# Moving the RMS-norm row sums and the index-key transpose from TensorE (ones matrix, identity) to DMA transposes of 16-bit planes

A Trainium2 kernel in raw Bass, reviewed for correctness before it was run.

## The reference

~~~python
import math
import jax, jax.numpy as jnp
from jax import lax
import numpy as np
D_MODEL = 2048
BATCH = 1
SEQ = 256
DEPTH = 1
CHUNK = 64
D_MIX = D_MODEL
HEAD_DIM = 128
D_A = D_MIX // 2
D_B = D_MIX - D_A
H_A = D_A // HEAD_DIM
H_B = D_B // HEAD_DIM
LEFT_CHUNKS = 8
BAND = (LEFT_CHUNKS + 1) * CHUNK
MAX_REL = 128
IDX_H = 16
IDX_D = 64
TOPK_MAX = 256
Q_BLOCK = 128
EPS = 1e-6
SPLIT_SIZES = [D_A, D_A, D_A, D_A, D_B, D_B, D_B, D_B, IDX_H * IDX_D, IDX_D, IDX_H]
D_IN = sum(SPLIT_SIZES)
kernel_name = "hybrid_chunked_relpos_dsa_block"
def rms_norm(x, g):
    xf = x.astype(jnp.float32)
    y = xf * lax.rsqrt(jnp.mean(xf * xf, axis=-1, keepdims=True) + EPS)
    return (y * g.astype(jnp.float32)).astype(x.dtype)
def alibi_slopes(n_heads):
    return jnp.asarray([2.0 ** (-8.0 * (h + 1) / n_heads) for h in range(n_heads)], dtype=jnp.float32)
def chunked_relpos_attention(q, k, v, rel_bias):
    B, T, H, Dh = q.shape
    nc = T // CHUNK
    pad = LEFT_CHUNKS * CHUNK
    qc = q.reshape(B, nc, CHUNK, H, Dh)
    kp = jnp.pad(k, ((0, 0), (pad, 0), (0, 0), (0, 0)))
    vp = jnp.pad(v, ((0, 0), (pad, 0), (0, 0), (0, 0)))
    band = jnp.arange(nc)[:, None] * CHUNK + jnp.arange(BAND)[None, :]
    kb = kp[:, band]
    vb = vp[:, band]
    key_pos = band - pad
    q_pos = jnp.arange(T).reshape(nc, CHUNK)
    valid = key_pos >= 0
    rel = jnp.clip(q_pos[:, :, None] - key_pos[:, None, :], -MAX_REL, MAX_REL) + MAX_REL
    bias = rel_bias.astype(jnp.float32)[:, rel]
    s = jnp.einsum('bcqhd,bckhd->bhcqk', qc, kb).astype(jnp.float32) * (Dh ** -0.5) + bias[None]
    s = jnp.where(valid[None, None, :, None, :], s, -jnp.inf)
    p = jax.nn.softmax(s, axis=-1).astype(v.dtype)
    o = jnp.einsum('bhcqk,bckhd->bcqhd', p, vb)
    return o.reshape(B, T, H, Dh)
def dsa_sparse_attention(q, k, v, q_idx, k_idx, w_idx, slopes):
    B, T, H, Dh = q.shape
    top = min(TOPK_MAX, T // 4)
    nb = T // Q_BLOCK
    key_chunk = jnp.arange(T) // CHUNK
    idx_scale = (IDX_H ** -0.5) * (IDX_D ** -0.5)
    gather = jax.vmap(lambda arr, ii: arr[ii])
    def block(i):
        start = i * Q_BLOCK
        qb = lax.dynamic_slice_in_dim(q, start, Q_BLOCK, axis=1)
        qib = lax.dynamic_slice_in_dim(q_idx, start, Q_BLOCK, axis=1)
        wib = lax.dynamic_slice_in_dim(w_idx, start, Q_BLOCK, axis=1)
        q_pos = start + jnp.arange(Q_BLOCK)
        logits = jnp.einsum('bqhd,bsd->bqhs', qib, k_idx).astype(jnp.float32)
        score = jnp.einsum('bqh,bqhs->bqs', wib.astype(jnp.float32) * idx_scale, jax.nn.relu(logits))
        admissible = key_chunk[None, :] <= (q_pos // CHUNK)[:, None]
        score = jnp.where(admissible[None], score, -jnp.inf)
        sel_score, sel = lax.top_k(score, top)
        sel_valid = jnp.isfinite(sel_score)
        kg = gather(k, sel)
        vg = gather(v, sel)
        s = jnp.einsum('bqhd,bqjhd->bhqj', qb, kg).astype(jnp.float32) * (Dh ** -0.5)
        dist = jnp.abs(q_pos[None, :, None] - sel).astype(jnp.float32)
        s = s - slopes[None, :, None, None] * dist[:, None]
        s = jnp.where(sel_valid[:, None], s, -jnp.inf)
        p = jax.nn.softmax(s, axis=-1).astype(v.dtype)
        return jnp.einsum('bhqj,bqjhd->bqhd', p, vg)
    out = lax.map(block, jnp.arange(nb))
    return jnp.transpose(out, (1, 0, 2, 3, 4)).reshape(B, T, H, Dh)
def setup_inputs(seed: int = 0) -> dict:
    key = jax.random.key(seed)
    kx, kg, kin, krb, kout, kf = jax.random.split(key, 6)
    x = jax.random.normal(kx, (BATCH, SEQ, D_MODEL), jnp.float32)
    norm_gain = 1.0 + 0.01 * jax.random.normal(kg, (DEPTH, D_MODEL), jnp.float32)
    w_in = jax.random.normal(kin, (DEPTH, D_MODEL, D_IN), jnp.float32) * (D_MODEL ** -0.5)
    rel_bias = 0.5 * jax.random.normal(krb, (DEPTH, H_A, 2 * MAX_REL + 1), jnp.float32)
    w_out = jax.random.normal(kout, (DEPTH, D_MIX, D_MODEL), jnp.float32) * (D_MIX ** -0.5)
    final_gain = 1.0 + 0.01 * jax.random.normal(kf, (D_MODEL,), jnp.float32)
    return {"x": x, "norm_gain": norm_gain, "w_in": w_in, "rel_bias": rel_bias,
            "w_out": w_out, "final_gain": final_gain}
def reference(x, norm_gain, w_in, rel_bias, w_out, final_gain):
    B, T, _ = x.shape
    offsets = [int(o) for o in np.cumsum(SPLIT_SIZES)[:-1]]
    slopes = alibi_slopes(H_B)
    for l in range(DEPTH):
        h = rms_norm(x, norm_gain[l])
        proj = jnp.einsum('btd,de->bte', h, w_in[l])
        qa, ka, va, ga, qb, kb, vb, gb, qi, ki, wi = jnp.split(proj, offsets, axis=-1)
        heads = lambda t, n: t.reshape(B, T, n, HEAD_DIM)
        out_a = chunked_relpos_attention(heads(qa, H_A), heads(ka, H_A), heads(va, H_A), rel_bias[l])
        out_b = dsa_sparse_attention(heads(qb, H_B), heads(kb, H_B), heads(vb, H_B),
                                     qi.reshape(B, T, IDX_H, IDX_D), ki, wi, slopes)
        ya = out_a.reshape(B, T, D_A) * jax.nn.silu(ga)
        yb = out_b.reshape(B, T, D_B) * jax.nn.silu(gb)
        y = jnp.concatenate([ya, yb], axis=-1)
        x = x + jnp.einsum('bte,ed->btd', y, w_out[l])
    return rms_norm(x, final_gain)
_drawn_inputs = setup_inputs
def setup_inputs(seed=0):
    import zlib
    import numpy as np
    out = dict(_drawn_inputs(seed))
    spreads = {}
    factors = {}
    for name, (base, spread) in spreads.items():
        noise = np.random.default_rng([zlib.crc32(name.encode()), seed]).standard_normal(out[name].shape)
        drawn = base * np.exp(spread * noise) if base else spread * noise
        out[name] = __import__('jax').numpy.asarray(drawn.astype(out[name].dtype))
    for name, factor in factors.items():
        out[name] = (out[name] * factor).astype(out[name].dtype)
    return out
~~~

## The kernel before

This version passed the check below.

Parts that the change does not touch are left out, as marked.

~~~python
import concourse.bass as bass
from concourse import mybir
from contextlib import ExitStack
P = 128
D = 2048
T = 256
TM = T // P
KT = D // P
CB = 512
HD = 128
HEADS = 8
CHUNK = 64
MAX_REL = 128
IDX_H, IDX_D = 16, 64
TOP = 64
EPS = 1e-6
NARROW = IDX_D + IDX_H
WIDE = CB + NARROW
WIDE_STEP = 640
PART = 320
REST = WIDE - PART
V_REST = CB - PART
QT = T - CHUNK
assert TOP == CHUNK
QK_SCALE = HD ** -0.5
IDX_SCALE = IDX_H ** -0.5 * IDX_D ** -0.5
BIG = 1e30
MASKED = -1e30
NOT_ADMITTED = -1e38
TAKEN = -3e38
G_TOKENS = 4
G_WIDE, G_QI, G_INDEX, G_VB, G_VA, G_QKA, G_GATE, G_OUT, G_END = 1, 2, 3, 8, 9, 10, 14, 18, 22
ROW_VB, VA_FIRST, ROW_VA = 6, 8, 9
UK = 2
UNITS = KT // UK
RING = 4
PAIRED = 4
HALVED = 2
PLAIN, BROAD = 0, 1
STARTS = ([(kind, u) for u in range(PAIRED) for kind in (PLAIN, BROAD)] +
          [(kind, u) for kind in (PLAIN, BROAD) for u in range(PAIRED, UNITS)])
PLAIN_END = STARTS.index((PLAIN, UNITS - 1)) + 1
SQUARES = {PLAIN_END - 4: (0, 1), PLAIN_END - 3: (2, 3), PLAIN_END - 2: (4, 5), PLAIN_END - 1: (6,), PLAIN_END: (7,)}
def hybrid_block(nc, xT, x, norm_gain, w_blocks, w_narrow, rel_bias, wo_blocks, final_gain, out):
# ... lines 45 to 47 left out
    ALU = mybir.AluOpType
    ACT = mybir.ActivationFunctionType
    AX = mybir.AxisListType
    ds = bass.ds
    with ExitStack() as ctx:
        def sb(name, shape, dt=f32):
            return ctx.enter_context(nc.sbuf_tensor(name, shape, dt))
        def pb(name, shape):
            return ctx.enter_context(nc.psum_tensor(name, shape, f32))
        def sem(name):
            return ctx.enter_context(nc.semaphore(name))
# ... lines 59 to 86 left out
        top1 = sb("top1", [P, 8])
        top0 = sb("top0", [P, 8])
        carrier = sb("carrier", [P, 1])
        dist = sb("dist", [P, T])
        dist1 = sb("dist1", [P, T])
        dist0 = sb("dist0", [P, P])
        bias = sb("bias", [P, HEADS, T])
        bias_ext = sb("bias_ext", [HEADS, 3 * P])
        neg_slope = sb("neg_slope", [P, HEADS])
        ones_mat = sb("ones_mat", [P, P])
        rk = sb("rk", [P, T])
        q_rate = sb("q_rate", [P, TM])
        q_unit = sb("q_unit", [P, TM])
        idx_rate = sb("idx_rate", [P, TM])
        w_early = sb("w_early", [P, IDX_H])
        i_half = sb("i_half", [P, P])
        ones = sb("ones", [P, 1])
        probs = sb("probs", [P, 2, P + T])
        p0, p1 = probs[:, :, 0:P], probs[:, :, P:P + T]
        pT0, pT1 = probs_T[:, :, 0:T], probs_T[:, :, T:T + P]
        neg_max = sb("neg_max", [P, 2, 2])
        neg_top = sb("neg_top", [P, 2, 2])
        p_sum = sb("p_sum", [P, 2, 2])
        p_inv = sb("p_inv", [P, 2, 2])
        t_gate = sb("t_gate", [P, TM, CB])
        relu1 = t_gate[:, 0, :].rearrange("p (h t) -> p h t", h=2)
        relu0 = t_gate[:, 1, 0:2 * P].rearrange("p (h t) -> p h t", h=2)
        z = sb("z", [P, TM, CB])
        gate = z[:, :, :].rearrange("p h (f t) -> p h f t", f=2)
        ident = sb("ident", [P, P])
        gain = sb("gain", [P, KT])
        fgain = sb("fgain", [P, D])
        ssq = sb("ssq", [P, TM])
        rstd = sb("rstd", [P, TM])
        zsq = sb("zsq", [P, TM, 4])
        zpart = sb("zpart", [P, TM])
        zrstd = sb("zrstd", [P, TM])
        xT_land = qk[:, :, :].rearrange("p c t -> p (c t)").rearrange("p (k t) -> p k t", k=KT)
        acc = pb("acc", [P, 4 * CB])
# ... lines 126 to 144 left out
        cleared = sem("cleared")
        patterned = sem("patterned")
        a0_done = sem("a0_done")
        ahi_done = sem("ahi_done")
        alo_done = sem("alo_done")
        half_hi = sem("half_hi")
        half_lo = sem("half_lo")
        squared = sem("squared")
        summed = sem("summed")
        diag_step = sem("diag_step")
        ssq_made = sem("ssq_made")
        std_done = sem("std_done")
        rstd_done = sem("rstd_done")
        w_scaled = sem("w_scaled")
        kit_done = sem("kit_done")
        aux_read = [sem(f"aux{i}_read") for i in range(4)]
        v_hi_done = sem("v_hi_done")
        acc_out = [sem("acc0_out"), sem("acc1_out")]
        feat_out = sem("feat_out")
        low_out = sem("low_out")
        rated = sem("rated")
        raw_max = sem("raw_max")
        q_staged = sem("q_staged")
        qk_rest = sem("qk_rest")
# ... lines 169 to 211 left out
        vector_scaled = sem("vector_scaled")
        proj_out = sem("proj_out")
        proj_split = sem("proj_split")
        proj_turned = sem("proj_turned")
        proj_joined = sem("proj_joined")
        ext_dram = nc.dram_tensor("ext_dram", (HEADS, 3 * P), f32, kind="Internal").ap()
        AUX0_INDEX, AUX0_PAIRS = 1, 9
        AUX1_INDEX, AUX1_PAIRS = 1, 5
        N_LATE, N_GATE, N_END = 4, 8, 12
        AUX3_PAIRS = 1
        HALF = CHUNK
        def flat(t):
            return t.rearrange("p a b -> p (a b)")
        v0_hi_flat, v0_lo_flat, v1_flat = (flat(t[:, :, :]) for t in (v0_hi, v0_lo, v1))
        o_flat = o[:, :, :, :].rearrange("p b m c -> p (b m c)")
        x_square = o_flat.rearrange("p (u c) -> p u c", u=UNITS)
        x_sum = x_square[:, 0, :]
        bias_back = o_flat[:, D:2 * D].rearrange("p (h k) -> p h k", h=HEADS)
        w_hi4 = hi_slots[:, :, 0:UK * CB].rearrange("p r (k c) -> p r k c", k=2 * UK)
        w_lo4 = lo_slots[:, :, 0:UK * CB].rearrange("p r (k c) -> p r k c", k=2 * UK)
        raw_wide = raw_slots[:, :, :].rearrange("p r (k c) -> p r k c", k=UK)
        hi_wide, lo_wide = (t[:, :, :].rearrange("p r (k c) -> p r k c", k=UK) for t in (hi_slots, lo_slots))
        nhi_flat, nlo_flat = parts_hi[:, :], parts_lo[:, :]
        ki_hi, ki_both = nhi_flat[:, 0:2 * T], nhi_flat[:, 4 * T:5 * T]
        qi_twice = (nhi_flat[:, 2 * T:2 * T + 2 * QT], nlo_flat[:, 0:2 * QT])
        qi_lo = nlo_flat[:, 2 * T:2 * T + 2 * QT]
        rows = (slice(0, IDX_D), slice(IDX_D, P))
# ... lines 239 to 241 left out
        WORDS = 2 * (P + T)
        planes = flat(qiT[:, :, :]).bitcast(u16)[:, 0:2 * WORDS].rearrange("p (s n) -> p s n", s=2)
        planes_T = flat(qiT[:, :, :]).bitcast(u16)[:, 2 * WORDS:4 * WORDS].rearrange("p (s n) -> p s n", s=2)
        def halves(words):
            return flat(words[:, :, :]).bitcast(u16).rearrange("p (n s) -> p s n", s=2)
        PROJ_WORDS = 4 * T
# ... lines 248 to 265 left out
        VECTOR_PARTS = ((0, slice(0, D // 2)), (0, slice(D // 2, D)), (1, slice(0, CB)), (1, slice(CB, 2 * CB)),
                        (1, slice(2 * CB, 1408)))
        SCALAR_PART = slice(1408, D)
        V_COLUMNS = (slice(0, PART), slice(PART, CB))
        block = ctx.enter_context(nc.Block())
        @block.sync
        def _(sp):
            def load(u, src):
                sp.dma_start(w_raw[:, u % RING, :], src).then_inc(w_landed[u % RING], 16)
            def load_features(u, rows):
                half, j = u // 4, u % 4
                c = (j % 2) * CB + half * T
                sp.dma_start(w_raw[:, u % RING, :].rearrange("p (q c) -> p q c", q=4),
                             rows[:, 4 * (j // 2):4 * (j // 2) + 4, c:c + T]).then_inc(w_landed[u % RING], 16)
            def load_narrow(p, u):
                sp.dma_start(raw_wide[:, p % RING, :, CB:WIDE],
                             w_narrow[:, u * UK * NARROW:(u + 1) * UK * NARROW].rearrange("p (k c) -> p k c", k=UK)
                             ).then_inc(nw_landed[p % RING], 16)
            def load_xT(u):
                k = slice(UK * u, UK * u + UK)
                sp.dma_start(xT_land[:, k, :], xT[:, k, :]).then_inc(xT_landed[u], 16)
            for u in range(HALVED):
                for kk in range(UK):
                    c = slice(kk * CB, kk * CB + CB)
                    landed = half_landed if kk == 0 else w_landed
                    if u == 0 and kk == 1:
                        sp.dma_start(xT_land[:, 1, :], xT[:, 1, :]).then_inc(xT_landed[0], 16)
                    sp.dma_start(w_raw[:, 2 * u, c], w_blocks[VA_FIRST, u, :, c]).then_inc(landed[2 * u], 16)
                    if kk == 0:
                        load_narrow(2 * u + 1, u)
                    sp.dma_start(raw_wide[:, 2 * u + 1, kk, 0:CB],
                                 w_blocks[ROW_VB, u, :, c]).then_inc(landed[2 * u + 1], 16)
                load_xT(u + 1)
            for p, (kind, u) in enumerate(STARTS):
                if p >= 2 * HALVED:
                    sp.wait_ge(lo_done, p - RING + 1)
                    if kind == PLAIN:
                        load(p, w_blocks[VA_FIRST, u, :, :])
                        if u + 1 < UNITS:
                            load_xT(u + 1)
                    else:
                        load_narrow(p, u)
                        sp.dma_start(raw_wide[:, p % RING, :, 0:CB],
                                     w_blocks[ROW_VB, u, :, :].rearrange("p (k c) -> p k c", k=UK)
                                     ).then_inc(w_landed[p % RING], 16)
            def turn_planes(pair):
                sp.wait_ge(planes_made, pair + 1)
                sp.dma_start_transpose(flat(planes_T).rearrange("p (t q) -> p t q", q=P),
                                       flat(planes)).then_inc(planes_turned, 16)
            def feature_block(g, row):
                for u in range(UNITS):
                    sp.wait_ge(lo_done, g * UNITS + (u - RING + 1))
                    load_features(u, w_blocks[ds(row, 1), :, :, :].rearrange("o u p c -> p (o u) c"))
            def token_block(g, row, pair=None, n=None):
                for u in range(UNITS):
                    sp.wait_ge(lo_done, g * UNITS + (u - RING + 1))
                    load(u, w_blocks[ds(row, 1), u, :, :].rearrange("o p c -> (o p) c"))
                    if u == 2 and pair is not None:
                        turn_planes(pair)
                    if u == 6 and n is not None:
                        turn_projection(n)
            def turn_projection(n):
                sp.wait_ge(proj_split, n + 1)
                source, turned = proj_planes(n)
                sp.dma_start_transpose(flat(turned).rearrange("p (t q) -> p t q", q=P),
                                       flat(source)).then_inc(proj_turned, 16)
            with sp.Fori(G_QI, G_TOKENS) as g:
                feature_block(g, g - G_QI)
            for g in range(G_TOKENS, G_VA):
                token_block(g, g - G_QI if g < G_VB else ROW_VB + 1, n=g - G_TOKENS - 1 if g > G_TOKENS else None)
            token_block(G_VA, ROW_VA)
            token_block(G_QKA, G_QKA)
            for pair in range(HEADS - 1):
                g = pair + G_QKA + 1
                token_block(g, g, pair, pair + N_LATE)
            def out_unit(g, u):
                sp.wait_ge(lo_done, g * UNITS + (u - RING + 1))
                load(u, wo_blocks[ds(g - G_OUT, 1), u, :, :].rearrange("o p c -> (o p) c"))
            for u in range(UNITS):
# ... lines 345 to 350 left out
                for u in range(UNITS):
                    out_unit(g, u)
            for n, (m, c) in enumerate(VECTOR_PARTS):
                sp.wait_ge(vector_scaled, n + 1)
                sp.dma_start(out[m * P:m * P + P, c], z_gain[:, m, c]).then_inc(out_landed, 16)
            sp.wait_ge(out_landed, 16 * (len(VECTOR_PARTS) + 1))
        @block.gpsimd
        def _(pool):
            pool.dma_start(gain[:, :], norm_gain).then_inc(gain_landed, 16)
            nc.gpsimd.memset(ident[:, :], 0.0).then_inc(cleared, 1)
            nc.gpsimd.memset(ones[:, :], 1.0).then_inc(cleared, 1)
            nc.gpsimd.memset(ones_mat[:, :], 1.0).then_inc(cleared, 1)
            for h in range(HEADS):
                nc.gpsimd.memset(neg_slope[:, h:h + 1], -(2.0 ** (-8.0 * (h + 1) / HEADS))).then_inc(cleared, 1)
            pool.wait_ge(cleared, 3 + HEADS)
            nc.gpsimd.affine_select(out=ident[:, :], in_=ident[:, :], compare_op=ALU.not_equal, fill=1.0,
                                    base=0, pattern=[[-1, P]], channel_multiplier=1).then_inc(patterned, 1)
            nc.gpsimd.iota(dist[:, :], pattern=[[-1, T]], base=P, channel_multiplier=1,
                           allow_small_or_imprecise_dtypes=True).then_inc(patterned, 1)
            pool.wait_ge(xT_landed[UNITS - 1], 16)
            pool.dma_start(bias_ext[:, 0:2 * MAX_REL + 1], rel_bias).then_inc(row_landed, 16)
            pool.wait_ge(ext_ready, 1)
            pool.dma_start(ext_dram, bias_ext[:, :]).then_inc(ext_stored, 16)
            def split_q(i):
                pool.wait_ge(feat_out, i + 1)
                for h in range(2):
                    nc.gpsimd.tensor_tensor(qi_twice[h][rows[h], :], qiT[rows[h], i, :],
                                            ones[rows[h], :].broadcast_to((IDX_D, 2 * QT)),
                                            ALU.mult).then_inc(qhi_done, 1)
                for h in range(2):
                    pool.wait_ge(qhi_done, 2 * i + h + 1)
                    pool.dma_start(qi_twice[h][rows[1 - h], :], qi_twice[h][rows[h], :]).then_inc(qi_doubled, 16)
                for h in range(2):
                    nc.gpsimd.tensor_tensor(qi_lo[rows[h], :], qiT[rows[h], i, :],
                                            qi_twice[h][rows[h], :].bitcast(f32), ALU.subtract).then_inc(qnow_ready, 1)
            split_q(0)
            pool.wait_ge(ext_stored, 16)
            pool.wait_ge(summed, UNITS)
            windows = bass.AP(tensor=ext_dram.tensor, offset=ext_dram.offset + 1,
                              ap=[[1, P], [3 * P, HEADS], [1, T]])
            pool.dma_start(bias_back, windows).then_inc(bias_landed, 16)
            for i in range(1, 4):
                pool.wait_ge(iscored0, i)
                split_q(i)
            pool.dma_start(fgain[:, :], final_gain.partition_broadcast(P)).then_inc(fgain_landed, 16)
            def split_projection(n):
                pool.wait_ge(proj_out, n + 1)
                nc.gpsimd.tensor_copy(proj_planes(n)[0], halves(z)).then_inc(proj_split, 1)
                pool.wait_ge(proj_split, n + 1)
            pool.wait_ge(qnow_ready, 8)
            def join_late(n):
                pool.wait_ge(proj_turned, 16 * n + 16)
                nc.gpsimd.tensor_copy(proj_home(n), proj_planes(n)[1].rearrange("p s (c n) -> p s c n", c=2)
                                      ).then_inc(proj_joined, 1)
                pool.wait_ge(proj_joined, n + 1)
            x_rows = x_flat.rearrange("p (m d) -> p m d", m=TM)
            for n in range(N_LATE, N_END):
# ... lines 408 to 414 left out
        def _(pe):
# ... lines 416 to 489 left out
            for p, (kind, u) in enumerate(STARTS):
                if p >= 2 * HALVED:
                    a_pass = (plain_pass, broad_pass)[kind]
                    pe.wait_ge(alo_done, UK * u + UK)
                    pe.wait_ge(lo_done, p + 1)
                    for k in range(UK * u, UK * u + UK):
                        a_pass(p, k, a_hi, hi_slots)
                        a_pass(p, k, a_hi, lo_slots)
                        last = a_pass(p, k, a_lo, hi_slots, stop=(k == KT - 1))
                    last.then_inc(mm_done, 1)
                if p == PLAIN_END:
                    pe.wait_ge(cleared, 3 + HEADS)
                    pe.wait_ge(summed, UNITS)
                    nc.tensor.matmul(aux[2][:, 0:T], ones_mat[:, :], x_sum[:, 0:T], start=True,
                                     stop=True).then_inc(ssq_made, 1)
            both_out(1)
            for u in range(UNITS):
                if u == 4:
                    both_out(2)
                feature_unit(G_QI, u, CHUNK)
                if u == 5:
                    pe.wait_ge(patterned, 1)
                    pe.wait_ge(aux_read[1], 1)
                    for m in range(TM):
                        last = nc.tensor.transpose(aux[0][:, m * P:m * P + P], ki_nat[:, m, :], ident[:, :])
                    last.then_inc(kit_done, 1)
            def index_late(i, c):
                pe.wait_ge(klo_done, 1)
                pe.wait_ge(kboth_done, 1)
                pe.wait_ge(qnow_ready, 2 * i + 2)
                pe.wait_ge(qi_doubled, 32 * i + 32)
                pe.wait_ge(aux_read[0], 2 * i + (AUX0_INDEX + c))
                t1 = slice(P + c * P, P + c * P + P)
                nc.tensor.matmul(aux[0][:, :], qi_lo[:, t1], ki_hi, start=True, stop=False)
                for h in range(2):
# ... lines 525 to 527 left out
            def index_early(i):
                pe.wait_ge(aux_read[1], i + AUX1_INDEX)
                early = [t[:, 0:P] for t in (qi_lo, *qi_twice)]
                nc.tensor.matmul(aux[1][:, 0:2 * P], early[0], ki_hi.rearrange("p (h t) -> p h t", h=2)[:, :, 0:P],
# ... lines 532 to 549 left out
            for i in range(1, 4):
# ... lines 551 to 553 left out
                else:
                    pe.wait_ge(proj_out, g - G_TOKENS - 1)
                for u in range(UNITS):
                    unit(g, u)
# ... lines 558 to 562 left out
            with pe.Fori(G_VB - 1, G_VA + 1) as g:
                pe.wait_ge(proj_out, g - (G_TOKENS + 1))
                for u in range(UNITS):
                    unit(g, u)
            def score_pair(pair, k_chunk):
                pe.wait_ge(q_staged, pair + 1)
                pe.wait_ge(aux_read[0], pair + AUX0_PAIRS)
                pe.wait_ge(aux_read[1], AUX1_PAIRS)
                if pair > 0:
                    pe.wait_ge(biased, pair)
# ... lines 573 to 575 left out
                    nc.tensor.matmul(late, q_hi[:, h, :], k_hi[:, h, :], start=True, stop=False)
                    nc.tensor.matmul(late, q_hi[:, h, :], k_lo[:, h, :], start=False, stop=False)
                    nc.tensor.matmul(late, q_lo[:, h, :], k_hi[:, h, :], start=False, stop=True)
                for h in range(2):
                    last = nc.tensor.matmul(aux[1][:, h * P:h * P + P], q_early[:, h, :],
                                            flat(qk[:, ds(k_chunk, 1), h * T:h * T + P]), start=True, stop=True)
                last.then_inc(scored, 1)
            def value_pair(pair):
                pe.wait_ge(pt_lo_done, pair + 1)
                pe.wait_ge(aux_read[3], pair + AUX3_PAIRS)
                heads = [slice(2 * pair * HD + h * HD, 2 * pair * HD + (h + 1) * HD) for h in range(2)]
                for h, c in enumerate(heads):
                    nc.tensor.matmul(aux[3][:, h * T + P:h * T + T], v1_flat[:, c], pT1[:, h, :],
                                     start=(h == 0), stop=False, skip_group_check=True)
                for h, c in enumerate(heads):
                    dst = aux[3][:, h * T:h * T + T]
                    rows_hi, rows_lo = pT_hi[:, h * T:h * T + T], pT_lo[:, h * T:h * T + T]
                    nc.tensor.matmul(dst, v0_hi_flat[:, c], rows_hi, start=False, stop=False, skip_group_check=True)
                    nc.tensor.matmul(dst, v0_lo_flat[:, c], rows_hi, start=False, stop=False, skip_group_check=True)
# ... lines 595 to 635 left out
        def _(act):
# ... lines 637 to 665 left out
            for u in range(HALVED):
                for kk in range(UK):
# ... lines 668 to 673 left out
                    if k > 0:
                        a_part(k)
                    act.wait_ge(landed[2 * u], 16)
                    nc.scalar.activation(w_hi[:, 2 * u, kk, :], w_raw[:, 2 * u, kk * CB:kk * CB + CB],
                                         ACT.Copy).then_inc((half_hi, hi_done)[kk], 1)
                    if kk == 0:
                        act.wait_ge(nw_landed[2 * u + 1], 16)
                    act.wait_ge(landed[2 * u + 1], 16)
                    nc.scalar.activation(hi_wide[:, 2 * u + 1, kk, 0:WIDE], raw_wide[:, 2 * u + 1, kk, :],
                                         ACT.Copy).then_inc((half_hi, hi_done)[kk], 1)
# ... lines 684 to 690 left out
                        for k in range(UK * u, UK * u + UK):
                            a_part(k)
                        split_hi(0, p)
                    else:
                        split_hi_wide(p)
                    for v in SQUARES.get(p, ()):
                        square_x(v)
                if p == len(STARTS) - 2:
                    nc.scalar.preload_act_table(ACT.Sqrt)
            act.wait_ge(aux_read[3], 1)
            nc.scalar.activation(rstd[:, :], ssq[:, :], ACT.Sqrt).then_inc(std_done, 1)
            act.wait_ge(rstd_done, 1)
            act.wait_ge(mm_done, PLAIN_END)
            nc.scalar.activation(v0_hi_flat[:, 2 * CB:3 * CB], acc[:, 0:CB], ACT.Copy,
                                 scale=rstd[:, 0:1]).then_inc(v_hi_done, 1)
            nc.scalar.preload_act_table(ACT.Exp)
            for c in range(4):
                split_hi(G_QI, c)
            act.wait_ge(mm_done, G_WIDE * UNITS + UNITS)
            for c, src in zip(V_COLUMNS, (acc[:, 2 * CB:2 * CB + PART], aux[0][:, 0:V_REST])):
                last = nc.scalar.activation(v0_hi_flat[:, c], src, ACT.Copy, scale=rstd[:, 0:1])
            last.then_inc(v_hi_done, 1)
            for c in range(4, 8):
                split_hi(G_QI, c)
                if c == 6:
                    features_low(G_QI, 0, QT)
            split_hi(G_QI, 8)
            split_hi(G_QI, 9)
            act.wait_ge(aux_read[0], 1)
            nc.scalar.activation(ki_hi, flat(ki_bd[:, :, :]), ACT.Copy).then_inc(khi_done, 1)
            nc.scalar.activation(ki_both[rows[0], :], ki_bd[rows[0], 0, :], ACT.Copy).then_inc(kboth_done, 1)
            split_hi(G_QI, 10)
            split_hi(G_QI, 11)
            features_low(G_QI, 1, QT)
            split_hi(G_QI, 12)
            split_hi(G_QI, 13)
            def late_relu(i, c):
                act.wait_ge(iscored, 2 * i + (c + 1))
                act.wait_ge(isum_done, 2 * i + (c + 1))
                nc.scalar.activation(flat(relu1[:, :, :]), aux[0][:, :], ACT.Relu).then_inc(aux_read[0], 1)
            def early_relu(i):
                act.wait_ge(iscored0, i + 1)
                act.wait_ge(isum0_done, i + 1)
                nc.scalar.activation(flat(relu0[:, :, :]), aux[1][:, 0:2 * P], ACT.Relu).then_inc(aux_read[1], 1)
            def projection_out(g):
                act.wait_ge(mm_done, g * UNITS + UNITS)
# ... lines 737 to 910 left out
        def _(dve):
# ... lines 912 to 963 left out
            def add_square(u):
                dve.wait_ge(squared, u + 1)
                if u > 1:
                    dve.wait_ge(summed, u - 1)
                nc.vector.tensor_tensor(x_sum, x_sum, x_square[:, u, :], ALU.add).then_inc(summed, 1)
            for p, (kind, u) in enumerate(STARTS):
                if p >= 2 * HALVED:
# ... lines 971 to 974 left out
                    else:
                        split_lo_wide(p)
                    for v in SQUARES.get(p - 1, ()):
                        if v > 0:
                            add_square(v)
                    if p == PLAIN_END + 1:
                        dve.wait_ge(summed, UNITS - 1)
                        nc.vector.tensor_tensor(x_sum[:, 0:T], x_sum[:, 0:T], x_sum[:, T:2 * T],
                                                ALU.add).then_inc(summed, 1)
            nc.vector.memset(iscore1[:, :], 0.0).then_inc(isum_done, 1)
            nc.vector.memset(iscore0[:, :], 0.0).then_inc(isum0_done, 1)
            dve.wait_ge(patterned, 2)
            nc.vector.scalar_tensor_tensor(dist[:, :], dist[:, :], -1.0, dist[:, :], ALU.mult,
                                           ALU.max).then_inc(pen_step, 1)
            dve.wait_ge(ssq_made, 1)
            nc.vector.tensor_scalar(rk[:, :], aux[2][:, 0:T], 1.0 / D, EPS, ALU.mult, ALU.add).then_inc(aux_read[2], 1)
            dve.wait_ge(aux_read[2], 1)
            own = dist1[:, :].rearrange("p (m t) -> p m t", m=TM)
            nc.vector.tensor_tensor(own, rk[:, :].rearrange("p (m t) -> p m t", m=TM),
                                    ident[:, :].unsqueeze(1).broadcast_to((P, TM, P)), ALU.mult).then_inc(diag_step, 1)
            dve.wait_ge(diag_step, 1)
            nc.vector.tensor_reduce(ssq[:, :], own, AX.X, ALU.add).then_inc(aux_read[3], 1)
            dve.wait_ge(std_done, 1)
            nc.vector.reciprocal(rstd[:, :], rstd[:, :]).then_inc(rstd_done, 1)
            dve.wait_ge(rstd_done, 1)
            nc.vector.tensor_scalar(q_rate[:, :], rstd[:, :], QK_SCALE, None, ALU.mult).then_inc(rated, 1)
            nc.vector.scalar_tensor_tensor(idx_rate[:, :], rstd[:, :], IDX_SCALE, rstd[:, :], ALU.mult,
                                           ALU.mult).then_inc(rated, 1)
            dve.wait_ge(rated, 2)
            nc.vector.reciprocal(q_unit[:, :], q_rate[:, :]).then_inc(rated, 1)
            dve.wait_ge(mm_done, PLAIN_END)
            block_out(0, 1, slice(2 * CB, 3 * CB))
            dve.wait_ge(row_landed, 16)
            last_bias = bias_ext[:, 2 * MAX_REL:2 * MAX_REL + 1]
            nc.vector.tensor_copy(bias_ext[:, 2 * MAX_REL + 1:3 * P],
                                  last_bias.broadcast_to((HEADS, P - 1))).then_inc(ext_ready, 1)
            for c in range(4):
                split_lo(G_QI, c)
# ... lines 1013 to 1021 left out
                                           v0_hi_flat[:, V_COLUMNS[1]].bitcast(f32), ALU.mult, ALU.subtract)
            split_lo(G_QI, 4)
            nc.vector.tensor_scalar(w_early[:, :], aux[0][:, V_REST + IDX_D:REST], idx_rate[:, 0:1], None,
                                    ALU.mult).then_inc(w_scaled, 1)
            nc.vector.tensor_scalar(w_idx1[:, :], aux[1][:, V_REST + IDX_D:REST], idx_rate[:, 1:2], None, ALU.mult)
            for m in range(TM):
                for h in range(2):
                    last = nc.vector.tensor_scalar(ki_nat[:, m, h * IDX_D:(h + 1) * IDX_D],
                                                   aux[m][:, V_REST:V_REST + IDX_D], rstd[:, m:m + 1], None, ALU.mult)
            last.then_inc(aux_read[1], 1)
            dve.wait_ge(w_scaled, 1)
            for f in range(2):
                nc.vector.tensor_copy(w_idx0[rows[f], :, :],
                                      w_early[CHUNK:P, :].rearrange("p (i f h) -> p i f h", i=4, f=2)[:, :, f, :])
            for c in range(5, 8):
                split_lo(G_QI, c)
                if c == 6:
                    queries_out(G_QI, 0, 0)
            split_lo(G_QI, 8)
            split_lo(G_QI, 9)
            dve.wait_ge(kit_done, 1)
            dve.wait_ge(zeroed, 3)
            nc.vector.tensor_copy(ki_bd[0:IDX_D, 0, :], aux[0][0:IDX_D, 0:T])
            nc.vector.tensor_copy(ki_bd[IDX_D:P, 1, :], aux[0][IDX_D:P, 0:T]).then_inc(aux_read[0], 1)
            split_lo(G_QI, 10)
            split_lo(G_QI, 11)
            queries_out(G_QI, 1, 1)
            dve.wait_ge(khi_done, 1)
            nc.vector.tensor_tensor(ki_both[rows[1], :], ki_bd[rows[1], 1, :], ki_hi[rows[1], T:2 * T].bitcast(f32),
                                    ALU.subtract).then_inc(klo_done, 1)
            split_lo(G_QI, 12)
            split_lo(G_QI, 13)
            def split_projection(n):
                dve.wait_ge(proj_out, n + 1)
                nc.vector.tensor_copy(proj_planes(n)[0], halves(z)).then_inc(proj_split, 1)
            for i in range(4):
                g = i + G_INDEX
# ... lines 1059 to 1063 left out
                def late_sum(c):
                    dve.wait_ge(aux_read[0], 2 * i + (AUX0_INDEX + c + 1))
                    dve.wait_ge(isum_done, 2 * i + (c + 1))
                    for h in range(2):
# ... lines 1068 to 1070 left out
                        nc.vector.scalar_tensor_tensor(
                            iscore1[:, :], relu1[:, h, :], w_idx1[:, head:head + 1], iscore1[:, :],
                            ALU.mult, ALU.add).then_inc((isum_step, isum_done)[h], 1)
                def early_sum():
                    dve.wait_ge(aux_read[1], i + (AUX1_INDEX + 1))
                    dve.wait_ge(isum0_done, i + 1)
                    for h in range(2):
                        if h == 1:
                            dve.wait_ge(isum0_step, i + 1)
                        nc.vector.scalar_tensor_tensor(
                            iscore0[:, :], relu0[:, h, :], w_idx0[:, i, h:h + 1], iscore0[:, :],
                            ALU.mult, ALU.add).then_inc((isum0_step, isum0_done)[h], 1)
                split_lo(g, 6)
                split_lo(g, 7)
# ... lines 1085 to 1142 left out
            for h in (0, HEADS // 2):
                nc.vector.tensor_copy(bias[:, h:h + HEADS // 2, :],
                                      bias_back[:, h:h + HEADS // 2, ::-1]).then_inc(bias_turned, 1)
            dve.wait_ge(bias_turned, 2)
            nc.vector.memset(bias[0:HALF, :, T - CHUNK:T], MASKED).then_inc(bias_masked, 1)
# ... lines 1148 to 1161 left out
            dve.wait_ge(pen_step, 3)
            nc.vector.tensor_tensor(dist1[:, :], dist1[:, :], dist[:, :], ALU.add).then_inc(pen_step, 1)
            nc.vector.tensor_tensor(dist0[:, :], dist0[:, :], dist[:, P:T], ALU.add).then_inc(pen_step, 1)
            dve.wait_ge(pen_step, 5)
            dve.wait_ge(rated, 3)
            for d, m in ((dist1, 1), (dist0, 0)):
                nc.vector.tensor_scalar(d[:, :], d[:, :], q_unit[:, m:m + 1], None, ALU.mult).then_inc(pen_step, 1)
            dve.wait_ge(bias_masked, 1)
            dve.wait_ge(pen_step, 7)
            dve.wait_ge(cleared, 3 + HEADS)
            def maxima(pair, rated_max):
                for t, p in enumerate((p1, p0)):
                    if t == 0:
                        dve.wait_ge(aux_read[0], pair + (AUX0_PAIRS + 1))
                    else:
                        dve.wait_ge(biased, pair + 1)
                    last = nc.vector.tensor_reduce(neg_max[:, t, :], p[:, :, :], AX.X, ALU.max, negate=True)
                    if rated_max:
                        last.then_inc(raw_max, 1)
# ... lines 1181 to 1184 left out
            def bias_b(pair):
# ... lines 1186 to 1188 left out
                for t, (p, d, bank, n) in enumerate(((p1, dist1, aux[0], T), (p0, dist0, aux[1], P))):
                    for h in range(2):
                        last = nc.vector.scalar_tensor_tensor(p[:, h, :], d[:, :], neg_slope[:, ds(2 * pair + h, 1)],
                                                              bank[:, h * n:h * n + n], ALU.mult, ALU.add)
                    last.then_inc(aux_read[0] if t == 0 else biased, 1)
            def bias_a(i):
                pair = i + 4
                dve.wait_ge(scored, pair + 1)
                dve.wait_ge(planes_made, pair)
                nc.vector.scalar_tensor_tensor(p1[:, :, :], aux[0][:, :].rearrange("p (h k) -> p h k", h=2),
                                               q_rate[:, 1:2], bias[:, ds(2 * i, 2), :], ALU.mult,
                                               ALU.add).then_inc(aux_read[0], 1)
                nc.vector.scalar_tensor_tensor(p0[:, :, :], aux[1][:, 0:2 * P].rearrange("p (h k) -> p h k", h=2),
                                               q_rate[:, 0:1], bias[:, ds(2 * i, 2), P:T], ALU.mult,
                                               ALU.add).then_inc(biased, 1)
            def normalise(pair):
                dve.wait_ge(exp_done, pair + 1)
                nc.vector.reciprocal(flat(p_inv[:, :, :]), flat(p_sum[:, :, :])).then_inc(inv_done, 1)
                dve.wait_ge(inv_done, pair + 1)
                for t, p in enumerate((p1, p0)):
# ... lines 1209 to 1312 left out
_OFFSETS = {"qa": 0, "ka": 1024, "va": 2048, "ga": 3072, "qb": 4096, "kb": 5120, "vb": 6144, "gb": 7168, "qi": 8192}
_STREAM = ["qi", "qb", "kb", "vb", "va", "qa", "ka", "gb", "ga"]
def kernel(x, norm_gain, w_in, rel_bias, w_out, final_gain):
# ... lines 1316 to 1336 left out
    args = [nc.dram_tensor(name, a.shape, mybir.dt.from_np(a.dtype), kind="ExternalInput").ap()
            for name, a in arrays.items()]
    out = nc.dram_tensor("out", (T, D), mybir.dt.float32, kind="ExternalOutput").ap()
# ... lines 1340 to 1343 left out
~~~

## The change

The change removes the ones-matrix matmul, the identity matrix and the PE transposes. The norm's cross-partition sum and the index keys' transpose now go through the DMA crossbar instead: each fp32 array is split into two uint16 planes, turned by `dma_start_transpose` on the SP queue, and rejoined by VectorE. The row sums then become an ordinary free-axis `tensor_reduce`. Scratch for the planes is carved out of `o_flat`, whose squares are dead by then. PE loses its side jobs, three SBUF tensors go away, and the semaphore counts are adjusted to match.

~~~diff
--- before.py
+++ after.py
@@ -92,10 +92,8 @@
         dist0 = sb("dist0", [P, P])
         bias = sb("bias", [P, HEADS, T])
         bias_ext = sb("bias_ext", [HEADS, 3 * P])
         neg_slope = sb("neg_slope", [P, HEADS])
-        ones_mat = sb("ones_mat", [P, P])
-        rk = sb("rk", [P, T])
         q_rate = sb("q_rate", [P, TM])
         q_unit = sb("q_unit", [P, TM])
         idx_rate = sb("idx_rate", [P, TM])
         w_early = sb("w_early", [P, IDX_H])
@@ -112,9 +110,8 @@
         relu1 = t_gate[:, 0, :].rearrange("p (h t) -> p h t", h=2)
         relu0 = t_gate[:, 1, 0:2 * P].rearrange("p (h t) -> p h t", h=2)
         z = sb("z", [P, TM, CB])
         gate = z[:, :, :].rearrange("p h (f t) -> p h f t", f=2)
-        ident = sb("ident", [P, P])
         gain = sb("gain", [P, KT])
         fgain = sb("fgain", [P, D])
         ssq = sb("ssq", [P, TM])
         rstd = sb("rstd", [P, TM])
@@ -150,14 +147,19 @@
         half_hi = sem("half_hi")
         half_lo = sem("half_lo")
         squared = sem("squared")
         summed = sem("summed")
-        diag_step = sem("diag_step")
+        sums_split = sem("sums_split")
+        sums_turned = sem("sums_turned")
+        sums_joined = sem("sums_joined")
+        ssq_step = sem("ssq_step")
         ssq_made = sem("ssq_made")
+        keys_split = sem("keys_split")
+        keys_turned = sem("keys_turned")
+        keys_made = sem("keys_made")
         std_done = sem("std_done")
         rstd_done = sem("rstd_done")
         w_scaled = sem("w_scaled")
-        kit_done = sem("kit_done")
         aux_read = [sem(f"aux{i}_read") for i in range(4)]
         v_hi_done = sem("v_hi_done")
         acc_out = [sem("acc0_out"), sem("acc1_out")]
         feat_out = sem("feat_out")
@@ -217,16 +219,21 @@
         ext_dram = nc.dram_tensor("ext_dram", (HEADS, 3 * P), f32, kind="Internal").ap()
         AUX0_INDEX, AUX0_PAIRS = 1, 9
         AUX1_INDEX, AUX1_PAIRS = 1, 5
         N_LATE, N_GATE, N_END = 4, 8, 12
-        AUX3_PAIRS = 1
+        AUX3_PAIRS = 0
         HALF = CHUNK
         def flat(t):
             return t.rearrange("p a b -> p (a b)")
         v0_hi_flat, v0_lo_flat, v1_flat = (flat(t[:, :, :]) for t in (v0_hi, v0_lo, v1))
         o_flat = o[:, :, :, :].rearrange("p b m c -> p (b m c)")
         x_square = o_flat.rearrange("p (u c) -> p u c", u=UNITS)
         x_sum = x_square[:, 0, :]
+        def small(n):
+            return o_flat[:, 2 * CB + n * T:2 * CB + n * T + T]
+        sum_planes, sum_planes_T, key_planes, key_planes_T = (
+            small(n).bitcast(u16).rearrange("p (s n) -> p s n", s=2) for n in (0, 1, 3, 4))
+        sum_words = small(2)
         bias_back = o_flat[:, D:2 * D].rearrange("p (h k) -> p h k", h=HEADS)
         w_hi4 = hi_slots[:, :, 0:UK * CB].rearrange("p r (k c) -> p r k c", k=2 * UK)
         w_lo4 = lo_slots[:, :, 0:UK * CB].rearrange("p r (k c) -> p r k c", k=2 * UK)
         raw_wide = raw_slots[:, :, :].rearrange("p r (k c) -> p r k c", k=UK)
@@ -311,12 +318,17 @@
             def turn_planes(pair):
                 sp.wait_ge(planes_made, pair + 1)
                 sp.dma_start_transpose(flat(planes_T).rearrange("p (t q) -> p t q", q=P),
                                        flat(planes)).then_inc(planes_turned, 16)
-            def feature_block(g, row):
+            def turn_small(source, turned, split, landed):
+                sp.wait_ge(split, 1)
+                sp.dma_start_transpose(flat(turned).rearrange("p (t q) -> p t q", q=P), flat(source)).then_inc(landed, 16)
+            def feature_block(g, row, *turns):
                 for u in range(UNITS):
                     sp.wait_ge(lo_done, g * UNITS + (u - RING + 1))
                     load_features(u, w_blocks[ds(row, 1), :, :, :].rearrange("o u p c -> p (o u) c"))
+                    if u == 0:
+                        turn_small(*turns)
             def token_block(g, row, pair=None, n=None):
                 for u in range(UNITS):
                     sp.wait_ge(lo_done, g * UNITS + (u - RING + 1))
                     load(u, w_blocks[ds(row, 1), u, :, :].rearrange("o p c -> (o p) c"))
@@ -328,10 +340,10 @@
                 sp.wait_ge(proj_split, n + 1)
                 source, turned = proj_planes(n)
                 sp.dma_start_transpose(flat(turned).rearrange("p (t q) -> p t q", q=P),
                                        flat(source)).then_inc(proj_turned, 16)
-            with sp.Fori(G_QI, G_TOKENS) as g:
-                feature_block(g, g - G_QI)
+            feature_block(G_QI, 0, sum_planes, sum_planes_T, sums_split, sums_turned)
+            feature_block(G_INDEX, 1, key_planes, key_planes_T, keys_split, keys_turned)
             for g in range(G_TOKENS, G_VA):
                 token_block(g, g - G_QI if g < G_VB else ROW_VB + 1, n=g - G_TOKENS - 1 if g > G_TOKENS else None)
             token_block(G_VA, ROW_VA)
             token_block(G_QKA, G_QKA)
@@ -356,16 +368,11 @@
             sp.wait_ge(out_landed, 16 * (len(VECTOR_PARTS) + 1))
         @block.gpsimd
         def _(pool):
             pool.dma_start(gain[:, :], norm_gain).then_inc(gain_landed, 16)
-            nc.gpsimd.memset(ident[:, :], 0.0).then_inc(cleared, 1)
             nc.gpsimd.memset(ones[:, :], 1.0).then_inc(cleared, 1)
-            nc.gpsimd.memset(ones_mat[:, :], 1.0).then_inc(cleared, 1)
             for h in range(HEADS):
                 nc.gpsimd.memset(neg_slope[:, h:h + 1], -(2.0 ** (-8.0 * (h + 1) / HEADS))).then_inc(cleared, 1)
-            pool.wait_ge(cleared, 3 + HEADS)
-            nc.gpsimd.affine_select(out=ident[:, :], in_=ident[:, :], compare_op=ALU.not_equal, fill=1.0,
-                                    base=0, pattern=[[-1, P]], channel_multiplier=1).then_inc(patterned, 1)
             nc.gpsimd.iota(dist[:, :], pattern=[[-1, T]], base=P, channel_multiplier=1,
                            allow_small_or_imprecise_dtypes=True).then_inc(patterned, 1)
             pool.wait_ge(xT_landed[UNITS - 1], 16)
             pool.dma_start(bias_ext[:, 0:2 * MAX_REL + 1], rel_bias).then_inc(row_landed, 16)
@@ -496,24 +503,13 @@
                         a_pass(p, k, a_hi, hi_slots)
                         a_pass(p, k, a_hi, lo_slots)
                         last = a_pass(p, k, a_lo, hi_slots, stop=(k == KT - 1))
                     last.then_inc(mm_done, 1)
-                if p == PLAIN_END:
-                    pe.wait_ge(cleared, 3 + HEADS)
-                    pe.wait_ge(summed, UNITS)
-                    nc.tensor.matmul(aux[2][:, 0:T], ones_mat[:, :], x_sum[:, 0:T], start=True,
-                                     stop=True).then_inc(ssq_made, 1)
             both_out(1)
             for u in range(UNITS):
                 if u == 4:
                     both_out(2)
                 feature_unit(G_QI, u, CHUNK)
-                if u == 5:
-                    pe.wait_ge(patterned, 1)
-                    pe.wait_ge(aux_read[1], 1)
-                    for m in range(TM):
-                        last = nc.tensor.transpose(aux[0][:, m * P:m * P + P], ki_nat[:, m, :], ident[:, :])
-                    last.then_inc(kit_done, 1)
             def index_late(i, c):
                 pe.wait_ge(klo_done, 1)
                 pe.wait_ge(kboth_done, 1)
                 pe.wait_ge(qnow_ready, 2 * i + 2)
@@ -581,9 +577,10 @@
                                             flat(qk[:, ds(k_chunk, 1), h * T:h * T + P]), start=True, stop=True)
                 last.then_inc(scored, 1)
             def value_pair(pair):
                 pe.wait_ge(pt_lo_done, pair + 1)
-                pe.wait_ge(aux_read[3], pair + AUX3_PAIRS)
+                if pair > 0:
+                    pe.wait_ge(aux_read[3], pair + AUX3_PAIRS)
                 heads = [slice(2 * pair * HD + h * HD, 2 * pair * HD + (h + 1) * HD) for h in range(2)]
                 for h, c in enumerate(heads):
                     nc.tensor.matmul(aux[3][:, h * T + P:h * T + T], v1_flat[:, c], pT1[:, h, :],
                                      start=(h == 0), stop=False, skip_group_check=True)
@@ -696,9 +693,9 @@
                     for v in SQUARES.get(p, ()):
                         square_x(v)
                 if p == len(STARTS) - 2:
                     nc.scalar.preload_act_table(ACT.Sqrt)
-            act.wait_ge(aux_read[3], 1)
+            act.wait_ge(ssq_made, 1)
             nc.scalar.activation(rstd[:, :], ssq[:, :], ACT.Sqrt).then_inc(std_done, 1)
             act.wait_ge(rstd_done, 1)
             act.wait_ge(mm_done, PLAIN_END)
             nc.scalar.activation(v0_hi_flat[:, 2 * CB:3 * CB], acc[:, 0:CB], ACT.Copy,
@@ -715,9 +712,9 @@
                 if c == 6:
                     features_low(G_QI, 0, QT)
             split_hi(G_QI, 8)
             split_hi(G_QI, 9)
-            act.wait_ge(aux_read[0], 1)
+            act.wait_ge(keys_made, 1)
             nc.scalar.activation(ki_hi, flat(ki_bd[:, :, :]), ACT.Copy).then_inc(khi_done, 1)
             nc.scalar.activation(ki_both[rows[0], :], ki_bd[rows[0], 0, :], ACT.Copy).then_inc(kboth_done, 1)
             split_hi(G_QI, 10)
             split_hi(G_QI, 11)
@@ -980,21 +977,24 @@
                     if p == PLAIN_END + 1:
                         dve.wait_ge(summed, UNITS - 1)
                         nc.vector.tensor_tensor(x_sum[:, 0:T], x_sum[:, 0:T], x_sum[:, T:2 * T],
                                                 ALU.add).then_inc(summed, 1)
+                        dve.wait_ge(summed, UNITS)
+                        nc.vector.tensor_copy(sum_planes, x_sum[:, 0:T].bitcast(u16).rearrange("p (n s) -> p s n", s=2)
+                                              ).then_inc(sums_split, 1)
             nc.vector.memset(iscore1[:, :], 0.0).then_inc(isum_done, 1)
             nc.vector.memset(iscore0[:, :], 0.0).then_inc(isum0_done, 1)
-            dve.wait_ge(patterned, 2)
+            dve.wait_ge(patterned, 1)
             nc.vector.scalar_tensor_tensor(dist[:, :], dist[:, :], -1.0, dist[:, :], ALU.mult,
                                            ALU.max).then_inc(pen_step, 1)
-            dve.wait_ge(ssq_made, 1)
-            nc.vector.tensor_scalar(rk[:, :], aux[2][:, 0:T], 1.0 / D, EPS, ALU.mult, ALU.add).then_inc(aux_read[2], 1)
-            dve.wait_ge(aux_read[2], 1)
-            own = dist1[:, :].rearrange("p (m t) -> p m t", m=TM)
-            nc.vector.tensor_tensor(own, rk[:, :].rearrange("p (m t) -> p m t", m=TM),
-                                    ident[:, :].unsqueeze(1).broadcast_to((P, TM, P)), ALU.mult).then_inc(diag_step, 1)
-            dve.wait_ge(diag_step, 1)
-            nc.vector.tensor_reduce(ssq[:, :], own, AX.X, ALU.add).then_inc(aux_read[3], 1)
+            dve.wait_ge(sums_turned, 16)
+            nc.vector.tensor_copy(sum_words.bitcast(u16).rearrange("p (n s) -> p s n", s=2),
+                                  sum_planes_T).then_inc(sums_joined, 1)
+            dve.wait_ge(sums_joined, 1)
+            nc.vector.tensor_reduce(ssq[:, :], sum_words.rearrange("p (m q) -> p m q", m=TM), AX.X,
+                                    ALU.add).then_inc(ssq_step, 1)
+            dve.wait_ge(ssq_step, 1)
+            nc.vector.tensor_scalar(ssq[:, :], ssq[:, :], 1.0 / D, EPS, ALU.mult, ALU.add).then_inc(ssq_made, 1)
             dve.wait_ge(std_done, 1)
             nc.vector.reciprocal(rstd[:, :], rstd[:, :]).then_inc(rstd_done, 1)
             dve.wait_ge(rstd_done, 1)
             nc.vector.tensor_scalar(q_rate[:, :], rstd[:, :], QK_SCALE, None, ALU.mult).then_inc(rated, 1)
@@ -1027,9 +1027,12 @@
             for m in range(TM):
                 for h in range(2):
                     last = nc.vector.tensor_scalar(ki_nat[:, m, h * IDX_D:(h + 1) * IDX_D],
                                                    aux[m][:, V_REST:V_REST + IDX_D], rstd[:, m:m + 1], None, ALU.mult)
-            last.then_inc(aux_read[1], 1)
+                last.then_inc(aux_read[m], 1)
+            for m in range(TM):
+                dve.wait_ge(aux_read[m], 1)
+            nc.vector.tensor_copy(key_planes, halves(ki_nat)).then_inc(keys_split, 1)
             dve.wait_ge(w_scaled, 1)
             for f in range(2):
                 nc.vector.tensor_copy(w_idx0[rows[f], :, :],
                                       w_early[CHUNK:P, :].rearrange("p (i f h) -> p i f h", i=4, f=2)[:, :, f, :])
@@ -1038,12 +1041,14 @@
                 if c == 6:
                     queries_out(G_QI, 0, 0)
             split_lo(G_QI, 8)
             split_lo(G_QI, 9)
-            dve.wait_ge(kit_done, 1)
+            dve.wait_ge(keys_turned, 16)
             dve.wait_ge(zeroed, 3)
-            nc.vector.tensor_copy(ki_bd[0:IDX_D, 0, :], aux[0][0:IDX_D, 0:T])
-            nc.vector.tensor_copy(ki_bd[IDX_D:P, 1, :], aux[0][IDX_D:P, 0:T]).then_inc(aux_read[0], 1)
+            for h in range(2):
+                last = nc.vector.tensor_copy(ki_bd[rows[h], h, :].bitcast(u16).rearrange("p (n s) -> p s n", s=2),
+                                             key_planes_T[rows[h], :, :])
+            last.then_inc(keys_made, 1)
             split_lo(G_QI, 10)
             split_lo(G_QI, 11)
             queries_out(G_QI, 1, 1)
             dve.wait_ge(khi_done, 1)
@@ -1167,9 +1172,9 @@
             for d, m in ((dist1, 1), (dist0, 0)):
                 nc.vector.tensor_scalar(d[:, :], d[:, :], q_unit[:, m:m + 1], None, ALU.mult).then_inc(pen_step, 1)
             dve.wait_ge(bias_masked, 1)
             dve.wait_ge(pen_step, 7)
-            dve.wait_ge(cleared, 3 + HEADS)
+            dve.wait_ge(cleared, 1 + HEADS)
             def maxima(pair, rated_max):
                 for t, p in enumerate((p1, p0)):
                     if t == 0:
                         dve.wait_ge(aux_read[0], pair + (AUX0_PAIRS + 1))
~~~

## The check

The check is the build for the chip, then a run in the instruction-level simulator with its race detector on. The run must end, and the outputs must be finite and agree with the reference within bounds. The ways it can end:

A. it passes
B. a data race: two accesses to the same memory (SBUF, PSUM or DRAM) that nothing orders, a PSUM bank conflict among them
C. a semaphore race: a wait that different increments can meet, or an increment or clear that is not ordered with a wait and can change what the wait sees
D. deadlock or hang: instructions wait on each other for ever, whether the build finds the cycle, the simulator stops, or the run times out
E. NaN or inf turns up in an output or on the way
F. wrong values: finite, but they differ from the reference by more than the check allows
G. a read of memory that was never written or still holds another tile's data, or an access out of bounds
H. the build refuses the kernel: no space, an operand or instruction that the hardware rules do not allow, or a check of the builder such as low-precision accumulation
I. the chip stops the program with an error

## The review, before the run

**Scratch in `o_flat` (least trusted).** `small(n)` is `o_flat[:, 2 * CB + n * T:2 * CB + n * T + T]`, with CB = 512 and T = 256.
- n = 0: words 1024–1279, `sum_planes`.
- n = 1: 1280–1535, `sum_planes_T`.
- n = 2: 1536–1791, `sum_words`.
- n = 3: 1792–2047, `key_planes`.
- n = 4: 2048–2303, `key_planes_T`.

`bias_back` is `o_flat[:, D:2 * D]`, words 2048–4095. So `key_planes_T` lies exactly on head 0 of `bias_back`, on all 128 partitions.

Does anything order the two users?
- `key_planes_T` is written by SP's transpose, issued after `lo_done` ≥ 3·8−3 = 21 and `keys_split` ≥ 1, both reached just after `split_lo(G_QI, 4)`.
- VectorE reads it only after `split_lo(G_QI, 9)`, behind `dve.wait_ge(keys_turned, 16)`.
- `bias_back` is written by `pool.dma_start(bias_back, windows)`. Pool gets there after `split_q(0)` (`feat_out` ≥ 1), `ext_stored` and `summed` ≥ UNITS.
- The first `feat_out` appears to come from `queries_out(G_QI, 0, 0)`, which VectorE issues at c == 6, before it waits on `keys_turned`. `ext_ready` and `summed` come earlier still.

Nothing on Pool's path waits for `keys_turned` or `keys_made`, and SP waits for nothing of Pool's before the key transpose. The two DMA writes are therefore unordered, and so are the bias write and VectorE's read of the key planes. The Trainium skill's DMA page says that only a completion semaphore orders dependent DMAs; none stands here. In time, the bias load is issued one `split_q` after c == 6, close to the key read, so wrong keys are possible too. The race detector should report it whatever the timing.

**Other scratch.** Words 1024–2047 held squares 2 and 3. VectorE waits `summed` ≥ UNITS before writing `sum_planes`, so those squares are consumed. Safe.

**Layouts.** `turned[p, t, q] = source[q, 128t + p]`.
- `sum_words[p, m, q]` is therefore the partial for token 128m+p, and reducing over q gives `ssq[p, m]`.
- `ki_nat` repeats the 64 features twice, so `key_planes_T[rows[h]]` fits `ki_bd[rows[h], h, :]`.
- The uint16 copies are exact in fp32. The transpose form matches the existing `turn_planes`.

**Deadlock over SP.** PLAIN_END = 12.
- `sums_split` comes at p = 13. SP's wait at G_QI u = 0 is `lo_done` ≥ 13, and all STARTS loads are already issued, so VectorE reaches it.
- For the keys, SP blocks on `keys_split` only after the G_INDEX unit 0 load. VectorE needs only G_QI units up to 4 for that.
- `keys_turned` is awaited after `split_lo(G_QI, 9)`, whose load follows the transpose in SP's queue. There is no cycle.

**Semaphore counts.**
- `cleared` is now 1 + 8, and the visible VectorE wait is 1 + HEADS. `patterned` is 1 and is awaited as 1.
- `aux_read[0]` and `aux_read[1]` each get 1 from the `ki_nat` loop, so the INDEX bases of 1 still hold.
- `aux_read[3]` loses its first increment. `AUX3_PAIRS = 0` with `if pair > 0` matches that; `pair` is static there, since it builds Python slices.
- `aux_read[2]` loses its only visible increment, and no visible wait uses it.

**Lost Pool wait before `ones` is read.** The `cleared` wait ahead of `affine_select` is gone. The path iota → `patterned` → VectorE → `ext_ready` → Pool still orders the memset before `split_q(0)`.

**PSUM.** `index_late` reaches `aux[0]` after `aux_read[0]` ≥ 1 and `klo_done`. VectorE's and ScalarE's earlier reads precede those. Safe.

**Same-engine hazards on VectorE.** `summed` ≥ UNITS, `sums_joined`, `ssq_step` and the two `aux_read` waits cover the new read-after-write pairs.

Chances: A 5%, B 84%, C 1%, D 2%, E 0.5%, F 5%, G 1%, H 1.3%, I 0.2%.

Forecast: B.

## The result

The version failed with a data race.

~~~text
RaceCondition: Single-core race (core 0)
WRITE(o) without proper synchronization with prior op WRITE(o) that updates keys_turned to 16, but this WRITE only waited on keys_turned >= 0. Both are SDMA packets (numbered per (queue, engine) ring, over the whole run, in the order their producers registered them): prior is packets on HWDGE queue of SP (qSPDynamicHW) engines 0,1,2,3,4,5,6,7,8,9,10,11,12,13,14,15 (#46 on engine 0); current is packets on SWDGE queue 0 (qPoolDynamic) engines 0,1,2,3,4,5,6,7,8,9,10,11,12,13,14,15 (#5 on engine 0): different DMA queues, and nothing but a waited semaphore orders packets across queues. Remedy: wait [cut]
Prior Instruction I-121 :  SP DmaTransposeAnt wait:S[keys_split]>=1 out=[dt.uint16@o_set+4096:[[8192, 128], [128, 4], [1, 128]]] in=[dt.uint16@o_set+3584:[[8192, 128], [1, 512]]] tile_src_rows=16 tile_src_cols=128  update:S[keys_turned]+=16
Current Instruction I-528 :  PL DMACopy wait:S[summed]>=8 out=[dt.float32@o_set+2048:[[4096, 128], [256, 8], [1, 256]]] in=[dt.float32@ext_dram_set+1:[[1, 128], [384, 8], [1, 256]]] queue=qPoolDynamic mode=Copy oob_is_err=True cce_op=AluOpType.bypass single_packet=False ant_dge_precooked=False  update:S[bias_landed]+=16
~~~

## The repair

A later version passed the same check. Against the failing version:

~~~diff
--- before.py
+++ after.py
@@ -223,19 +223,19 @@
         AUX3_PAIRS = 0
         HALF = CHUNK
         def flat(t):
             return t.rearrange("p a b -> p (a b)")
         v0_hi_flat, v0_lo_flat, v1_flat = (flat(t[:, :, :]) for t in (v0_hi, v0_lo, v1))
         o_flat = o[:, :, :, :].rearrange("p b m c -> p (b m c)")
         x_square = o_flat.rearrange("p (u c) -> p u c", u=UNITS)
         x_sum = x_square[:, 0, :]
         def small(n):
-            return o_flat[:, 2 * CB + n * T:2 * CB + n * T + T]
+            return o_flat[:, CB + n * T:CB + n * T + T]
         sum_planes, sum_planes_T, key_planes, key_planes_T = (
             small(n).bitcast(u16).rearrange("p (s n) -> p s n", s=2) for n in (0, 1, 3, 4))
         sum_words = small(2)
         bias_back = o_flat[:, D:2 * D].rearrange("p (h k) -> p h k", h=HEADS)
         w_hi4 = hi_slots[:, :, 0:UK * CB].rearrange("p r (k c) -> p r k c", k=2 * UK)
         w_lo4 = lo_slots[:, :, 0:UK * CB].rearrange("p r (k c) -> p r k c", k=2 * UK)
         raw_wide = raw_slots[:, :, :].rearrange("p r (k c) -> p r k c", k=UK)
         hi_wide, lo_wide = (t[:, :, :].rearrange("p r (k c) -> p r k c", k=UK) for t in (hi_slots, lo_slots))
         nhi_flat, nlo_flat = parts_hi[:, :], parts_lo[:, :]
~~~

## Why

**The fault.** Two buffers share bytes of `o`, and nothing orders the two DMAs that fill them. The new scratch is cut by

`return o_flat[:, 2 * CB + n * T:2 * CB + n * T + T]`

With CB = 512 and T = 256, slice n covers words 1024 + 256n to 1279 + 256n. Five slices need 1280 words, so n = 4, `key_planes_T`, covers words 2048–2303. The existing line `bias_back = o_flat[:, D:2 * D]` starts at word 2048. So `key_planes_T` is exactly head 0 of `bias_back`, on all 128 partitions.

The message shows the same ranges.
- The transpose writes `dt.uint16@o_set+4096`, 4 × 128 elements per partition. In fp32 words that is 2048–2303. It reads `o_set+3584`, which is word 1792, the start of `key_planes`.
- The Pool DMA writes `dt.float32@o_set+2048` with pattern `[256, 8], [1, 256]`, words 2048–4095.

**Why nothing orders them.** The transpose runs on the SP queue behind `sp.wait_ge(split, 1)` and increments `keys_turned`. VectorE waits for it with `dve.wait_ge(keys_turned, 16)` only after `split_lo(G_QI, 9)`. Before `pool.dma_start(bias_back, windows)`, Pool waits on other events: `xT_landed`, `ext_ready`, the semaphores of `split_q(0)`, `ext_stored` and `summed`. None of these follows from `keys_turned`. Hence "only waited on keys_turned >= 0" and "different DMA queues".

The tool stopped at this write against write. VectorE's read of `key_planes_T` into `ki_bd` is a second conflict with the same Pool DMA: no Pool wait shown before that DMA follows from the read, which signals `keys_made`. The message does not report it.

**The repair.** One line changes: the base of `small` goes from `2 * CB` to `CB`. Slice n now covers words 512 + 256n to 767 + 256n:
- `sum_planes` 512–767 and `sum_planes_T` 768–1023;
- `sum_words` 1024–1279;
- `key_planes` 1280–1535 and `key_planes_T` 1536–1791.

All of it ends below word 2048, so the two DMAs no longer touch a common byte. This removes the cause; it does not merely quiet the check. No wait was added and none is needed.

The lower base is safe from below as well. The live part of `x_sum` is words 0–255. Words 512–1023 held square 1, which `add_square(1)` reads. VectorE writes `sum_planes` only after `dve.wait_ge(summed, UNITS)`, a count of 8 made of seven `add_square` calls and the final halving add. The squares are therefore spent.

Moving slices 0 to 3 had no conflict to cure; they move because all five share one base. Moving only `key_planes_T` to free words below 2048 should serve equally (not run). The semaphore edits of the change, such as `AUX3_PAIRS = 0`, the `aux_read[m]` increments and `cleared` at 1 + HEADS, had nothing to do with the fault. The repair leaves them as they are and passes.

**Not settled.** No output of the failing version is shown, so whether its values were also wrong in that run is unknown. The body of `queries_out` is left out, so the exact point at which `feat_out` lets Pool go on is not visible.

## On a chip

The fault is real on a chip. By the Trainium skill's "DMA: Bandwidth & Descriptors" page only a waited completion semaphore orders such DMAs, so either write may land last: bias words could replace the turned keys before VectorE reads them, or key planes could replace head 0's bias, with wrong values and no error. That rests on the page and the address ranges; how often the timing would do it is not shown.

## The review in hindsight

The review named the fault, both writers and the right letter. The deciding step was to turn `small(n)` into word ranges and set them beside the other views of the same tensor: "`key_planes_T` lies exactly on head 0 of `bias_back`". It then walked Pool's code up to the bias DMA and found no wait on `keys_turned` or `keys_made`, which is what the tool's "only waited on keys_turned >= 0" says.

It also separated the race from the harm. It argued that the detector would object whatever the timing, gave wrong values only a small chance, and marked the `feat_out` step as inferred with "appears".

Its other findings agree with the outcome: the semaphore counts, the layouts and the absence of a cycle are unchanged in the repaired version, which passes.

## What to carry to other kernels

When a change carves scratch out of a tensor that already has other views, write every view as a start and an end in one unit, the last slice included. Five slices of 256 words from 1024 end at 2304, past a view that begins at 2048. For any overlap, find a semaphore that one user raises when it is done and that the other waits on, directly or through other engines; a DMA that reads or overwrites what an earlier DMA writes gets no order from being issued later, on the same queue or on another. If words with no live user exist, moving the scratch there removes the overlap without a new wait; check the other users of the new words in the same way.
